# A change to a kernel

A Trainium2 kernel in raw Bass. Each change is traced through the code before it is run; then its result is given, and at the end why.

## The inputs

From the reference program:

~~~python
D_MODEL = 2048
BATCH = 1
SEQ = 256
DEPTH = 1
DEC_BATCH = 1
DEC_SEQ = 256
PAST_LEN = 128
RET_HEADS = 8
RET_DK = 128
RET_DV = 128
RET_QK = RET_HEADS * RET_DK
RET_WIDTH = RET_HEADS * RET_DV
CHUNK = 128
DIFF_HEADS = 8
DIFF_DQK = 64
DIFF_DV = 128
DIFF_QK = DIFF_HEADS * 2 * DIFF_DQK
DIFF_WIDTH = DIFF_HEADS * DIFF_DV
Q_BLOCK = 128
MIX_WIDTH = RET_WIDTH + DIFF_WIDTH
P_IN = 2 * RET_QK + 2 * RET_WIDTH + 2 * DIFF_QK + DIFF_WIDTH
PEER_HEADS = 8
PEER_NKEYS = 128
PEER_N = PEER_NKEYS * PEER_NKEYS
PEER_QDIM = 256
PEER_TOPK = 16
TOKEN_BLOCK = 128
EPS = 1e-6
kernel_name = "hybrid_retention_diffattn_peer_encoder"
_drawn_inputs = setup_inputs
def setup_inputs(seed: int = 0) -> dict:
    key = jax.random.key(seed)
    ks = jax.random.split(key, 32)
    f32 = jnp.float32
    nrm = lambda k, shape, s: jax.random.normal(k, shape, f32) * s
    base_logit = jnp.log(2.0 ** (5.0 + jnp.arange(RET_HEADS, dtype=f32)) - 1.0)
    return {
        "x_prompt": nrm(ks[0], (BATCH, SEQ, D_MODEL), 1.0),
        "x_sample": nrm(ks[1], (DEC_BATCH, DEC_SEQ, D_MODEL), 1.0),
        "c_prompt": nrm(ks[2], (BATCH, D_MODEL), 1.0),
        "c_sample": nrm(ks[3], (DEC_BATCH, D_MODEL), 1.0),
        "ada_w": nrm(ks[4], (DEPTH, D_MODEL, 6 * D_MODEL), 0.5 * D_MODEL ** -0.5),
        "ada_b": nrm(ks[5], (DEPTH, 6 * D_MODEL), 0.02),
        "mix_pre_w": 1.0 + nrm(ks[6], (DEPTH, D_MODEL), 0.02),
        "mix_post_w": 1.0 + nrm(ks[7], (DEPTH, D_MODEL), 0.02),
        "ffn_pre_w": 1.0 + nrm(ks[8], (DEPTH, D_MODEL), 0.02),
        "ffn_post_w": 1.0 + nrm(ks[9], (DEPTH, D_MODEL), 0.02),
        "w_in": nrm(ks[10], (DEPTH, D_MODEL, P_IN), D_MODEL ** -0.5),
        "w_out": nrm(ks[11], (DEPTH, MIX_WIDTH, D_MODEL), MIX_WIDTH ** -0.5),
        "ret_decay_fwd": base_logit[None] + nrm(ks[12], (DEPTH, RET_HEADS), 0.1),
        "ret_decay_bwd": base_logit[None] + nrm(ks[13], (DEPTH, RET_HEADS), 0.1),
        "ret_gn_w": 1.0 + nrm(ks[14], (DEPTH, RET_WIDTH), 0.02),
        "diff_lambda_q1": nrm(ks[15], (DEPTH, DIFF_DQK), 0.1),
        "diff_lambda_k1": nrm(ks[16], (DEPTH, DIFF_DQK), 0.1),
        "diff_lambda_q2": nrm(ks[17], (DEPTH, DIFF_DQK), 0.1),
        "diff_lambda_k2": nrm(ks[18], (DEPTH, DIFF_DQK), 0.1),
        "diff_subln_w": 1.0 + nrm(ks[19], (DEPTH, DIFF_DV), 0.02),
        "peer_w_query": nrm(ks[20], (DEPTH, D_MODEL, PEER_HEADS * PEER_QDIM), D_MODEL ** -0.5),
        "peer_sub_keys": nrm(ks[21], (DEPTH, PEER_HEADS, 2, PEER_NKEYS, PEER_QDIM // 2), (PEER_QDIM // 2) ** -0.5),
        "peer_u": nrm(ks[22], (DEPTH, PEER_N, D_MODEL), D_MODEL ** -0.5),
        "peer_v": nrm(ks[23], (DEPTH, PEER_N, D_MODEL), D_MODEL ** -0.5),
    }
def setup_inputs(seed=0):
    import zlib
    import numpy as np
    out = dict(_drawn_inputs(seed))
    spreads = {}
    factors = {'ffn_post_w': 8.0, 'ret_gn_w': 2.908}
    for name, (base, spread) in spreads.items():
        noise = np.random.default_rng([zlib.crc32(name.encode()), seed]).standard_normal(out[name].shape)
        drawn = base * np.exp(spread * noise) if base else spread * noise
        out[name] = __import__('jax').numpy.asarray(drawn.astype(out[name].dtype))
    for name, factor in factors.items():
        out[name] = (out[name] * factor).astype(out[name].dtype)
    return out
~~~

## The kernel

This version passes the check below. Parts that the changes do not touch are left out, as marked.

~~~python
import math
import numpy as np
P = 128
D = 2048
KD = D // P
SEQ = 256
GROUPS = 2
TPG = SEQ // P
NT = GROUPS * TPG
T = NT * P
HEADS = 8
QUARTERS = (0, 16, 48, 88, 128)
DQK = 64
# ... lines 14 to 19 left out
CHUNKS = (0, 1, 10, 2, 3, 11, 12, 4, 5, 13, 6, 7, 14, 8, 9, 15)
LATE = 3 * KD
HEAD_COLS = LATE // 8
PIECE = D // 2
# ... lines 24 to 27 left out
WT = KD * P
WV = KD // 4 * 3 * P
EPS = 1e-6
LAM_INIT = 0.8 - 0.6 * math.exp(-0.3 * 0)
PEER_HEADS = 8
NKEYS = 128
# ... lines 34 to 81 left out
def build_program(nc, x, ct, c_rows, ada_w, ada_wd, ada_wt, ada_b, rows, w_t, w_v, w_o, w_q, keys_t, decay, lams, post1, pre2, post2,
# ... lines 83 to 89 left out
    with ExitStack() as ctx:
# ... lines 91 to 110 left out
        x_sb = big_x[:, :].rearrange("p (t d) -> p t d", t=NT)
        h_hi = rounded("h_hi", H0, [P, KD, T])
        h_lo = rounded("h_lo", M0, [P, KD, T])
        w_raw = placed("w_raw", W0, [P, 2, WT])
        w_high = rounded("w_high", W0 + 2 * WT, [P, 2, WT])
        w_low = rounded("w_low", W0 + 4 * WT, [P, 2, WT])
# ... lines 117 to 131 left out
        dist = take(2 * 384).rearrange("p (s u) -> p s u", s=2)
# ... lines 133 to 144 left out
        lam_in = take(4 * DQK).rearrange("p (v d) -> p v d", v=4)
        silu_r, silu_re = (take(P)[0:GROUPS * KD, :] for _ in range(2))
        half_ring = [big_w[:, a:a + 2 * WT].rearrange("p (k n) -> p k n", n=NB) for a in (4 * WT, 0, 2 * WT)]
        junk_a = big_w[:, 6 * WT:6 * WT + D]
# ... lines 149 to 233 left out
        ss_x = take(8)
# ... lines 235 to 237 left out
        silu_e = take(2 * KD)
        lg_all = take(2 * HEADS)
        lg_t = [take(2 * HEADS) for _ in range(3)]
        lg_h = take(2)
        lam_dot = take(4)
        lam = take(2)
# ... lines 244 to 250 left out
        iota = sbuf("iota", [P, NKEYS])
        iota16 = iota[:, 0:TOPK]
# ... lines 253 to 270 left out
        silu_w = [placed(f"silu_w{g}", a, [P, D])[:, :] for g, a in enumerate((SM, SM + 5 * D))]
        col_ring_w = placed("col_ring_w", SM + D, [P, 2, PIECE])
# ... lines 273 to 279 stand in the diff
            dlog dtab ret_s ret_pd ret_v ret_n dif_s dif_sd dif_m dif_e dif_c dif_t dif_te dif_v dif_sq dif_n out_t out_te
            mix_hi mix_lo mix_lo_p mod2 wo_half wo_mm wo_ev coef_in coef o_sq x2_in x2_rest x1 x1_sq diag row_in h2 h2tr h2tr_ev h2tr_dv
# ... lines 282 to 286 left out
        S = {n: semaphore("s_" + n) for n in names}
        block = ctx.enter_context(nc.Block())
        def wait(eng, name, value):
            if not isinstance(value, int) or value > 0:
# ... lines 291 to 299 left out
        def _(sp):
# ... lines 301 to 307 stand in the diff
                wait(sp, "half_done", n - 2)
                sp.dma_start(half_ring[n % 3], ada_w[n]).then_inc(S[f"half_in{n % 3}"], 16)
            def dot_load(n):
# ... lines 311 to 321 stand in the diff
            for g in range(GROUPS):
                sp.dma_start(silu_a[:, g, :], silu_d[g:g + 1, :].partition_broadcast(P)).then_inc(S["silu_in"], 16)
            dot_load(0)
            dot_load(1)
            half_load(2)
            half_load(3)
            dot_load(2)
            dot_load(3)
            half_load(4)
            half_load(5)
            dot_load(4)
            dot_load(5)
            half_load(6)
            half_load(7)
            dot_load(6)
            dot_load(7)
            half_load(8)
            dot_load(8)
            half_load(9)
            dot_load(9)
            def piece_load(h, n):
                wait(sp, "w_low", 8 * h + n - 1)
                if n < 4:
                    sp.dma_start(w_raw[:, n % 2, :], w_t[ds(h, 1), n].rearrange("a p k c -> p (a k c)")).then_inc(S[f"w_in{n % 2}"], 16)
                else:
                    sp.dma_start(w_raw[:, n % 2, 0:WV], w_v[ds(h, 1), n - 4].rearrange("a p k c -> p (a k c)"))\
                        .then_inc(S[f"w_in{n % 2}"], 16)
            def col_load(h, n):
                if not (isinstance(h, int) and h == 0 and n < 4):
# ... lines 351 to 357 left out
            def head_loads(h, first=False, second=False, last=False):
                for n in range(8):
                    if n == 0 and not first:
# ... lines 361 to 367 stand in the diff
                        mix_store(h - 2)
# ... lines 369 to 372 left out
            piece_load(0, 0)
# ... lines 374 to 379 stand in the diff
                sp.dma_start(mod_bias[g * LATE:(g + 1) * LATE, :], ada_b[0, 2 * D:5 * D].rearrange("(c p) -> c p", p=P))\
                    .then_inc(S["bias_in"], 16)
            sp.dma_start(rows2[0:2 * KD, :], ada_b[0, 3 * D:5 * D].rearrange("(c p) -> c p", p=P)).then_inc(S["bias_in"], 16)
            sp.dma_start(rows2[2 * KD:3 * KD, :], pre2[0].rearrange("(c p) -> c p", p=P)).then_inc(S["bias_in"], 16)
# ... lines 384 to 389 stand in the diff
            with sp.Fori(2, HEADS - 1) as h:
# ... lines 391 to 394 left out
            def wo_load(b, half):
                wait(sp, "w_low", 8 * HEADS + 2 * b + half - 1)
# ... lines 397 to 400 left out
            sp.wait_ge(S["proj"], 8 * HEADS)
# ... lines 402 to 412 left out
            def mod_row(dst, g, v, name):
                sp.dma_start(dst, mod_d[g:g + 1, v * D:(v + 1) * D].partition_broadcast(P)).then_inc(S[name], 16)
            sp.wait_ge(S["out_te"], 2 * HEADS)
            sp.dma_start(post1_sb, post1.partition_broadcast(P)).then_inc(S["coef_in"], 16)
            for g in range(GROUPS):
                mod_row(gate1_sb[g], g, 2, "coef_in")
            for g in range(GROUPS):
                sp.dma_start(silu_w[g], silu_d[g:g + 1, :].partition_broadcast(P)).then_inc(S["silu_w"], 16)
# ... lines 421 to 441 left out
            sp.dma_start(pre2_row, pre2.partition_broadcast(P)).then_inc(S["row_in"], 16)
# ... lines 443 to 517 left out
            for k in range(EARLY - 1, UNITS):
# ... lines 519 to 524 left out
                if kind == "up" and n == NKEYS - 1:
                    sp.dma_start(post2_sb, post2.partition_broadcast(P)).then_inc(S["fin_in"], 16)
                    for g in range(GROUPS):
                        sp.dma_start(gate2_sb[g], mod_d[g:g + 1, 5 * D:6 * D].partition_broadcast(P)).then_inc(S["fin_in"], 16)
# ... lines 529 to 538 left out
        def _(pe):
            mm = nc.tensor.matmul
            def ada_half(n):
# ... lines 542 to 544 left out
                for k in range(KD // 2):
                    kk = n % 2 * KD // 2 + k
                    last = mm(bank(j % 2)[0:GROUPS, :], silu_c[:, kk * GROUPS:(kk + 1) * GROUPS], half_ring[n % 3][:, k, :],
# ... lines 548 to 555 left out
            def x_turn(*ns):
                for n in ns:
                    wait(pe, "h_tmp", n - 3)
                    k = CHUNKS[n]
                    for t in range(NT):
# ... lines 561 to 567 stand in the diff
            ada_half(1)
            pe.wait_ge(S["cols_ev"], 1)
# ... lines 570 to 591 left out
            def split_products(b, parts, start, stop):
                (a_hi, a_lo), (b_hi, b_lo) = parts
# ... lines 594 to 611 stand in the diff
                            wait(pe, "proj_ev", 8 * h + t + 1)
                        for kk in range(KD // 4):
                            k = (n - 4) * KD // 4 + kk
                            c, toks = slice(kk * 3 * P, (kk + 1) * 3 * P), slice(t * P, (t + 1) * P)
                            last = split_products(bank(t)[:, 0:3 * P], ((h_hi[:, k, toks], h_lo[:, k, toks]),
                                                                        (w_high[:, r, c], w_low[:, r, c])), k == 0, k == KD - 1)
                        if n == 7:
                            last.then_inc(S["proj_v"], 1)
                if n < 7:
                    last.then_inc(S["proj"], 1)
                else:
                    wait(pe, "proj_v", NT * h + NT)
                    pe.sem_inc(S["proj"], 1)
            def ret_scores(a, g):
                wait(pe, "proj_ev", 8 * a + 2)
                wait(pe, "out_te", 2 * (a - 1) + g + 1)
                for s in range(TPG):
                    last = mm(bank(4 + g)[:, s * SEQ:(s + 1) * SEQ], k_t[:, (g * TPG + s) * P:(g * TPG + s + 1) * P],
                              q_t[:, g * SEQ:(g + 1) * SEQ], start=True, stop=True)
                last.then_inc(S["ret_s"], 1)
            def dif_scores(a, u):
# ... lines 633 to 639 left out
                for t in range(g * TPG, (g + 1) * TPG):
                    last = mm(b[:, t % TPG * SEQ:(t % TPG + 1) * SEQ], dq_t[m * DQK:(m + 1) * DQK, t * P:(t + 1) * P],
# ... lines 642 to 661 left out
            def dif_values(a, u):
# ... lines 663 to 668 left out
                for s in range(TPG):
                    last = mm(bank(6 + u % 2)[:, 0:P], attn_t[:, u, s, :], vd[:, g * TPG + s, 1, :],
                              start=s == 0, stop=s == TPG - 1)
                last.then_inc(S["dif_v"], 1)
            def out_transposes(a, w):
# ... lines 674 to 679 left out
                for t in range(NT):
                    last = nc.tensor.transpose(bank(4 + w)[:, t * P:(t + 1) * P], src[:, t, :], ident[:, :])
# ... lines 682 to 688 stand in the diff
                        for u in units:
                            f(a, u)
# ... lines 691 to 711 left out
            def wo_part(t, r, half, kks):
                for kk in kks:
                    n, c, toks = half * KD // 2 + kk, slice(kk * WOC, (kk + 1) * WOC), slice(t * P, (t + 1) * P)
                    k = K_ORDER[n]
                    last = split_products(bank(4 * r + t)[:, 0:WOC], ((mix_hi[:, k, toks], mix_lo[:, k, toks]),
                                                                      (w_high[:, half, c], w_low[:, half, c])), n == 0, n == KD - 1)
                return last
            def wo_block(b, r):
                for half in range(2):
                    wait(pe, "w_low", 8 * HEADS + 2 * b + half + 1)
# ... lines 722 to 751 left out
            pe.wait_ge(S["w_low"], 8 * HEADS + 1)
# ... lines 753 to 758 left out
            pe.wait_ge(S["w_low"], 8 * HEADS + 2)
# ... lines 760 to 899 left out
            for t, (at, n) in enumerate(STORES):
# ... lines 901 to 906 left out
                if t == 2:
                    pe.wait_ge(S["pick_x"], 1)
                    pe.wait_ge(S["gr_used"], 2 * DOTS)
                    for b in range(4):
                        last = mm(psum[n:P, y0 + b * NB:y0 + (b + 1) * NB], pick_x, acc_x[:, b * NB:(b + 1) * NB], start=True, stop=True)
                last.then_inc(S["yt_done"], 1)
# ... lines 913 to 925 stand in the diff
            def row_evacuate(j):
                act.wait_ge(S["half_done"], 2 * j + 2)
                wait(act, "row_t", j)
                acti(mod_row, bank(j % 2)[0:GROUPS, :], ACT.Copy).then_inc(S["ada_ev"], 1)
                act.wait_ge(S["row_t"], j + 1)
                wait(act, "mod_b", j - 1)
                acti(raw1[:, j % 2], bank(3)[:, 0:4 * GROUPS].rearrange("p (r c g) -> p r c g", r=2, c=2), ACT.Copy)\
                    .then_inc(S["ada_ev"], 1)
            def modulate(*ns):
                for n in ns:
                    k = CHUNKS[n]
                    if k < 2 * ROW_BLOCKS:
                        act.wait_ge(S["mod_b"], k // 2 + 1)
                    else:
                        act.wait_ge(S["mod_p"], k - 2 * ROW_BLOCKS + 1)
                    act.wait_ge(S["xtr"], n + 1)
                    wait(act, "h_low", n - 1)
                    for g in range(GROUPS):
                        last = acti(h_tmp[:, n % 2, g * SEQ:(g + 1) * SEQ], bank(4 + n % 4)[:, g * SEQ:(g + 1) * SEQ], ACT.Identity,
                                    scale=scale1[:, k, g:g + 1], bias=shift1[:, k, g:g + 1])
                    last.then_inc(S["h_tmp"], 1)
# ... lines 947 to 953 stand in the diff
            modulate(0, 1, 2)
            row_evacuate(1)
            modulate(3, 4, 5)
            row_evacuate(2)
            modulate(6, 7, 8)
            row_evacuate(3)
            modulate(9, 10, 11)
            def split_high(h, n):
                wait(act, f"w_in{n % 2}", 16 * (4 * h + n // 2 + 1))
                wait(act, "proj", 8 * h + n - 1)
                w = WT if n < 4 else WV
                acti(w_high[:, n % 2, 0:w], w_raw[:, n % 2, 0:w], ACT.Copy).then_inc(S["w_high"], 1)
            def decay_exp(a):
                act.wait_ge(S["dlog"], a + 1)
                wait(act, "ret_pd", 2 * a)
                acti(decay_tab, decay_log, ACT.Exp).then_inc(S["dtab"], 1)
            def evacuate(h, n):
                if n < 4:
                    wait(act, "proj", 8 * h + n + 1)
                else:
                    wait(act, "proj_v", NT * h + n - 3)
                if n < 4:
                    wait(act, "ret_s" if n < 2 else "dif_s", 2 * h if n < 2 else 4 * h)
                    dst = (k_t, q_t, dk_t, dq_t)[n]
                    acti(dst, bank(n), ACT.Copy, scale=P ** -0.5 if n == 0 else 1.0).then_inc(S["proj_ev"], 1)
                else:
# ... lines 980 to 986 left out
                    acti(e_g[:, t, :], v[:, 1, :], ACT.Exp, scale=-1.0).then_inc(S["proj_ev"], 1)
            def soft_exp(a, u):
                wait(act, "dif_m", 4 * a + u // TPG * TPG + 2)
                for m in range(2):
                    last = acti(soft[:, u, m, :], soft[:, u, m, :], ACT.Exp, bias=nmax[:, u, m:m + 1],
                                accum_out=esum[:, u, m:m + 1])
# ... lines 993 to 1002 left out
            def out_evacuate(a, w):
# ... lines 1004 to 1006 left out
                scale = sub_w if w else cols[:, ds(GN + a, 1)]
                acti(mix_out_sb[:, w, :], bank(4 + w), ACT.Copy, scale=scale).then_inc(S["out_te"], 1)
            def head_step(h, a, last=False):
                def split(*ns):
                    if h is not None:
                        for n in ns:
                            if n < 8:
                                split_high(h, n)
                            elif not last:
                                split_high(h + 1, n - 8)
                def p(*ns):
                    if h is not None:
                        for n in ns:
                            evacuate(h, n)
                def step(f, *units):
                    if a is not None:
                        for u in units:
                            f(a, u)
                if a is not None:
# ... lines 1026 to 1043 left out
                p(4, 5, 6, 7)
                step(out_evacuate, 0, 1)
# ... lines 1046 to 1055 stand in the diff
                head_step(h, h - 1)
            head_step(HEADS - 1, HEADS - 2, last=True)
            def wo_high(b, half):
# ... lines 1059 to 1061 left out
                acti(w_high[:, half, :], w_raw[:, half, :], ACT.Copy).then_inc(S["w_high"], 1)
            def mix_high(w):
                act.wait_ge(S["mix_in"], 32)
                act.wait_ge(S["col_used"], HEADS * PIECES)
                ks = slice(w * HEADS, (w + 1) * HEADS - 1)
                acti(mix_hi[:, ks, :], mix_t[:, ks, :], ACT.Copy).then_inc(S["mix_hi"], 1)
            a = HEADS - 1
            decay_exp(a)
            act.wait_ge(S["proj"], 8 * HEADS)
# ... lines 1071 to 1086 left out
            for w in range(2):
                k = w * HEADS + a
                act.wait_ge(S["out_t"], 2 * a + w + 1)
                acti(mix_t[:, k, :], bank(4 + w), ACT.Copy, scale=sub_w if w else cols[:, GN + a:GN + a + 1]).then_inc(S["out_te"], 1)
                act.wait_ge(S["out_te"], 2 * a + w + 1)
                acti(mix_hi[:, k, :], mix_t[:, k, :], ACT.Copy).then_inc(S["mix_hi"], 1)
            for b in range(D // WOC):
                if b + 1 < D // WOC:
                    wo_high(b + 1, 0)
                for t in range(NT):
                    act.wait_ge(S["wo_mm"], b * NT + t + 1)
                    wait(act, "o_sq", b * NT + t - 3)
                    acti(junk_o[:, t, :], bank(4 * (b % 2) + t)[:, 0:WOC], ACT.Square, accum_out=ss_part[:, t, b:b + 1]).then_inc(S["o_sq"], 1)
                if b + 1 < D // WOC:
                    wo_high(b + 1, 1)
            def x1_square(t):
                act.wait_ge(S["x1"], t + 1)
                acti(x_t[t], o_sb[:, t, :], ACT.Square, accum_out=ss_x[:, 4 + t:5 + t]).then_inc(S["x1_sq"], 1)
            def h2_evacuate(t, kks):
                for kk in kks:
                    act.wait_ge(S["h2tr"], 4 * t + kk + 1)
                    for j in range(4):
                        k = 4 * kk + j
                        last = acti(h2_t[:, k, t * P:(t + 1) * P], bank(4 * (t % 2) + kk)[:, j * P:(j + 1) * P], ACT.Identity,
                                    scale=scale2_cols[:, t // TPG, k:k + 1], bias=shift2_cols[:, t // TPG, k:k + 1])
# ... lines 1112 to 1117 left out
            def query_evacuate(hd, m):
                wait(act, "q_mm", 2 * hd + m + 1)
                wait(act, "sc_mm", 2 * (hd - 1) + m + 1)
                acti(qt_sb[:, m, :], bank(m), ACT.Copy).then_inc(S["q_ev"], 1)
            def unit_high(k):
# ... lines 1123 to 1125 left out
                acti(raw_hi[:, k % 2, :], raw_ring[:, k % RAW, :], ACT.Copy).then_inc(S["un_hi"], 1)
            def up_gelu(k, b):
# ... lines 1128 to 1130 left out
                acti(kept(b) if b < EARLY else gelu_sb[:, b % 2, :], bank(b % 2)[:, 0:ND], ACT.Gelu).then_inc(S["gelu"], 1)
            def w_high_part(b):
                wait(act, "gated", b + 1)
                acti(w_hi[:, slot_of(b), :], kept(b) if b < EARLY else gelu_sb[:, b % 2, :], ACT.Copy).then_inc(S["w_hi"], 1)
# ... lines 1135 to 1141 left out
            for hd in range(PEER_HEADS):
                for m in range(2):
                    query_evacuate(hd, m)
                if hd == 0:
                    acti(h2_hi[:, :, :], h2_t[:, :, D0:D0 + ND], ACT.Copy).then_inc(S["h2_hi"], 1)
# ... lines 1147 to 1149 left out
            for k in range(PRE - 1):
                unit_high(k + 2)
                up_gelu(k, k)
                if k == 2:
                    act.wait_ge(S["gl_in"], 1)
                    acti(gates_e, gates_e, ACT.Exp).then_inc(S["gl_exp"], 1)
            unit_high(PRE + 1)
            act.wait_ge(S["bs_t"], 1)
            acti(by_slot[:, :, :], psum[:, 4 * NB:7 * NB].rearrange("p (v n) -> p v n", v=3)[:, :, 0:ND], ACT.Copy).then_inc(S["bs_ev"], 1)
# ... lines 1159 to 1177 left out
            for k in range(EARLY + 1, UNITS):
# ... lines 1179 to 1187 left out
                if k == TURN:
                    act.wait_ge(S["gr_used"], DOTS)
                    acti(hid_all, hid_all, ACT.Gelu).then_inc(S["hid_gelu"], 1)
            act.wait_ge(S["gr_used"], 2 * DOTS)
            for t in range(NT):
# ... lines 1193 to 1196 left out
                acti(gather_ring[:, 2, :], y, ACT.Square, accum_out=ss_out[:, t:t + 1]).then_inc(S["sq_done"], 1)
        @block.vector
        def _(dve):
            vec = nc.vector
            chain = [0]
            def link(ins):
                chain[0] += 1
                ins.then_inc(S["dve"], 1)
                dve.wait_ge(S["dve"], chain[0])
# ... lines 1206 to 1222 left out
            dve.wait_ge(S["silu_e"], 1)
            link(vec.tensor_scalar(silu_e, silu_e, 1.0, None, ALU.add))
            link(vec.reciprocal(silu_e, silu_e))
            vec.tensor_tensor(silu_c, silu_c, silu_e, ALU.mult).then_inc(S["silu"], 1)
            dve.wait_ge(S["silu_e"], 2)
# ... lines 1228 to 1260 stand in the diff
                vec.tensor_scalar(diag1[:, t, :], ident[:, :], rstd_x[:, t:t + 1], None, ALU.mult).then_inc(S["diag"], 1)
            def columns(k, shift_raw, scale_raw):
                vec.tensor_scalar(shift1[:, k, :], shift_raw, bias1[:, 0, k:k + 1], None, ALU.add)
                return vec.tensor_scalar(scale1[:, k, :], scale_raw, bias1[:, 1, k:k + 1], cols[:, PRE1 + k:PRE1 + k + 1], ALU.add, ALU.mult)
            def row_columns(j):
                dve.wait_ge(S["ada_ev"], 2 * j + 2)
                for c in range(2):
                    last = columns(2 * j + c, raw1[:, j % 2, 0, c, :], raw1[:, j % 2, 1, c, :])
                last.then_inc(S["mod_b"], 1)
            def dot_piece(n):
                piece, j, r = piece_ring[n % 3], n // 2 % 2, n % 2
                dve.wait_ge(S[f"col_in{n % 3}"], 16 * (n // 3 + 1))
                link(vec.tensor_tensor_reduce(out=junk_a, in0=piece, in1=silu_a[:, 0, :], scale=1.0, scalar=0.0, op0=ALU.mult,
                                              op1=ALU.add, accum_out=dots1[:, j, r, 0:1]))
                vec.tensor_tensor_reduce(out=piece, in0=piece, in1=silu_a[:, 1, :], scale=1.0, scalar=0.0, op0=ALU.mult,
                                         op1=ALU.add, accum_out=dots1[:, j, r, 1:2]).then_inc(S["pc_used"], 1)
                dve.wait_ge(S["pc_used"], n + 1)
            def dot_columns(m):
                columns(2 * ROW_BLOCKS + m, dots1[:, m % 2, 0, :], dots1[:, m % 2, 1, :]).then_inc(S["mod_p"], 1)
            row_columns(0)
# ... lines 1281 to 1292 stand in the diff
                link(vec.tensor_copy(lg_h, lg_all[:, ds(2 * a, 2)]))
                link(vec.tensor_scalar(decay_log, dist[:, 1, :], lg_h[:, 1:2], None, ALU.mult))
                vec.scalar_tensor_tensor(decay_log, dist[:, 0, :], lg_h[:, 0:1], decay_log, ALU.mult, ALU.add).then_inc(S["dlog"], 1)
# ... lines 1296 to 1303 left out
            def dif_soft(a, u, link):
                g, m = groups_of(u)
                units = slice(g * TPG, (g + 1) * TPG)
# ... lines 1307 to 1313 left out
            def dif_combine(a, u, link):
                wait(dve, "dif_e", 4 * a + u + 1)
                wait(dve, "dif_t", 4 * (a - 1) + u + 1)
                link(vec.reciprocal(coef[:, u, :], esum[:, u, :]))
                vec.tensor_scalar(coef[:, u, 1:2], coef[:, u, 1:2], lam[:, 0:1], None, ALU.mult)
# ... lines 1319 to 1351 left out
            def late_piece(n, w, silu, place, part, used):
# ... lines 1353 to 1355 left out
                vec.tensor_tensor_reduce(out=products, in0=w, in1=silu[0], scale=1.0, scalar=0.0, op0=ALU.mult, op1=ALU.add,
                                         accum_out=mod_part[:, half, 0, c:c + 1]).then_inc(S["col_a"], 1)
                wait(dve, "col_a", used + 1)
                vec.tensor_tensor_reduce(out=w, in0=w, in1=silu[1], scale=1.0, scalar=0.0, op0=ALU.mult, op1=ALU.add,
                                         accum_out=mod_part[:, half, 1, c:c + 1]).then_inc(S["col_used"], 1)
            def late_pieces(h, pieces):
                for n in pieces:
                    half, place = n % 2, n % 4
                    silu = [silu_b[:, g, half * PIECE:(half + 1) * PIECE] for g in range(GROUPS)]
# ... lines 1365 to 1369 left out
            def head_step(h, a, link):
                def step(f, *units):
                    if a is not None:
                        for u in units:
                            f(a, u, link)
                def late(*pieces):
                    if h is not None:
                        late_pieces(h, pieces)
                def gates_of(*tiles):
                    if h is not None:
# ... lines 1380 to 1387 left out
                if a is not None:
# ... lines 1389 to 1397 left out
                if h is not None:
                    late_sums(h, link)
                    decay_logs(h, link)
            def plain(ins, alone=False):
                link(ins)
            dve.wait_ge(S["rows_in"], 48)
            head_step(0, None, plain)
            head_step(1, 0, plain)
            PER_HEAD = 1 + 8 + (3 + RSQRT + 1) + 2 * (1 + RSQRT) + 8 + 2
            with dve.Fori(2, HEADS) as h:
# ... lines 1408 to 1429 left out
            def mix_low(ks, n):
                dve.wait_ge(S["mix_hi"], n)
                vec.tensor_tensor(mix_lo[:, ks, :], mix_t[:, ks, :], mix_hi[:, ks, :].bitcast(f32), ALU.subtract)\
# ... lines 1433 to 1435 left out
            mix_low(slice(0, HEADS - 1), 1)
# ... lines 1437 to 1462 left out
            def o_root(first):
                tiles = slice(first, first + 2)
                dve.wait_ge(S["o_sq"], LAST * NT + first + 2)
# ... lines 1466 to 1474 left out
            def x1_root(first):
                dve.wait_ge(S["x1_sq"], first + 2)
# ... lines 1477 to 1546 left out
            for hd in range(PEER_HEADS):
                route_head(hd)
                if hd == 0:
                    dve.wait_ge(S["h2_hi"], 1)
                    vec.tensor_tensor(h2_lo[:, :, :], h2_t[:, :, D0:D0 + ND], h2_hi[:, :, :].bitcast(f32), ALU.subtract)\
# ... lines 1552 to 1559 left out
            dve.wait_ge(S["route"], PEER_HEADS)
            by_head, by_head_e = (a.rearrange("p t (h k) -> p (t h) k", k=TOPK) for a in (gates, gates_e))
# ... lines 1562 to 1567 stand in the diff
            hot_d = cand.rearrange("p t (k i) -> p t k i", k=TOPK)
            link(vec.tensor_tensor(hot_d, last_f[:, 1].unsqueeze(3).to_broadcast(pairs),
# ... lines 1570 to 1575 left out
            link(vec.reciprocal(sums, sums))
# ... lines 1577 to 1582 left out
            for n, t in enumerate((0, NT - 1)):
# ... lines 1584 to 1588 left out
            for n in range(NGROUP):
                wait(dve, "g_mm", n - 3)
                shape = [P, GROUP, NKEYS]
                vec.tensor_tensor(hot[:, n % 4, 0, :, :], iota[:, :].unsqueeze(1).to_broadcast(shape),
                                  by_slot[:, 0, n * GROUP:(n + 1) * GROUP].unsqueeze(2).to_broadcast(shape), ALU.is_equal)
                for x in range(GROUP):
                    c = n * GROUP + x
                    last = vec.tensor_scalar(hot[:, n % 4, 1, x, :], iota[:, :], by_slot[:, 1, c:c + 1], by_slot[:, 2, c:c + 1],
# ... lines 1597 to 1609 left out
            def w_low_part(b):
                wait(dve, "w_hi", b + 1)
                vec.tensor_tensor(w_lo[:, slot_of(b), :], kept(b) if b < EARLY else gelu_sb[:, b % 2, :],
                                  w_hi[:, slot_of(b), :].bitcast(f32), ALU.subtract).then_inc(S["w_lo"], 1)
# ... lines 1614 to 1623 left out
            def dot(n):
# ... lines 1625 to 1629 left out
                vec.tensor_tensor_reduce(out=ring, in0=ring, in1=h2a if own else h2x, scale=1.0, scalar=0.0,
                                         op0=ALU.mult, op1=ALU.add, accum_out=hid_all[:, c:c + 1]).then_inc(S["gr_used"], 1)
# ... lines 1632 to 1693 left out
        def _(pool):
            def head_low(h, n):
                wait(pool, "w_high", 8 * h + n + 1)
                w = WT if n < 4 else WV
                nc.gpsimd.tensor_tensor(w_low[:, n % 2, 0:w], w_raw[:, n % 2, 0:w], w_high[:, n % 2, 0:w].bitcast(f32), ALU.subtract)\
                    .then_inc(S["w_low"], 1)
            def h_low_part(*ns):
                for n in ns:
                    pool.wait_ge(S["h_high"], n + 1)
# ... lines 1703 to 1714 stand in the diff
                for n in range(8):
                    head_low(h, n)
            def wo_low(b, half, pieces):
                wait(pool, "w_high", 8 * HEADS + 2 * b + half + 1)
                w = WT // pieces
                for n in range(pieces):
                    c = slice(n * w, (n + 1) * w)
                    last = nc.gpsimd.tensor_tensor(w_low[:, half, c], w_raw[:, half, c], w_high[:, half, c].bitcast(f32), ALU.subtract)
                last.then_inc(S["w_low"], 1)
# ... lines 1724 to 1726 left out
            for k in range(HEADS, 2 * HEADS - 1):
                nc.gpsimd.tensor_tensor(mix_lo[:, k, :], mix_t[:, k, :], mix_hi[:, k, :].bitcast(f32), ALU.subtract).then_inc(S["mix_lo_p"], 1)
# ... lines 1729 to 1734 stand in the diff
                ins.then_inc(S["pool"], 1)
                pool.wait_ge(S["pool"], steps[0])
            for hd in range(PEER_HEADS):
# ... lines 1738 to 1741 left out
                for m in range(2 if hd < PEER_HEADS - 1 else 1):
                    link(nc.gpsimd.tensor_tensor(onehot, part_f[:, m].unsqueeze(3).to_broadcast(pairs),
                                                 iota16.unsqueeze(1).unsqueeze(1).to_broadcast(pairs), ALU.subtract))
# ... lines 1745 to 1762 left out
_INS = ["x", "ct", "c_rows", "ada_w", "ada_wd", "ada_wt", "ada_b", "rows", "w_t", "w_v", "w_o", "w_q", "keys_t", "decay", "lams", "post1", "pre2", "post2",
        "u_t", "v_t", "u_tab", "v_tab", "ident", "dist", "alibi", "iota"]
def constants():
    s = np.arange(P)[:, None]
    rel = np.arange(384)[None, :] - P - s
    dist = np.stack([np.maximum(rel, 0), np.maximum(-rel, 0)], 1).astype(np.float32)
# ... lines 1769 to 1772 left out
    return {"ident": np.eye(P, dtype=np.float32), "dist": dist, "alibi": alibi,
            "iota": np.tile(np.arange(NKEYS, dtype=np.float32), (P, 1))}
# ... lines 1775 to 1824 left out
~~~

## The check

Each version is built for the chip and then run in the instruction-level simulator with its race detector on. The run must end, and the outputs must be finite and agree with the reference within bounds. A version can fail by a data race, a semaphore race, a deadlock, NaN or inf, wrong values, a read of memory that it has not written, or a refusal by the build. The simulator fills memory that was never written with NaN and refuses most reads of bytes that still belong to an earlier tile.

## Change 1, to the kernel above

~~~diff
--- before.py
+++ after.py
@@ -273,7 +273,7 @@
         psum = ctx.enter_context(nc.psum_tensor("ps_all", [P, 8 * NB], f32))
         def bank(i):
             return psum[:, i * NB:(i + 1) * NB]
-        names = """consts rows_in x_in sumsq silu_e silu colsT cols_ev lg_e lg_rdy
+        names = """consts rows_in iota_in x_in sumsq silu_e silu colsT cols_ev lg_e lg_rdy
             silu_rows silu_out silu_in col_in0 col_in1 col_in2 col_in3 col_a col_used late_cols late_t late_row late_out bias_in silu_w gate2_cols gate2_t gate2_bias gate2_row gate2_out
             half_in0 half_in1 half_in2 half_done ada_ev row_t mod_b mod_p pc_used xtr h_tmp h_high h_low
             w_in0 w_in1 w_high w_low mix_out mix_in alibi_in proj proj_v proj_ev gate
@@ -301,7 +301,6 @@
             sp.dma_start(silu_c, ct).then_inc(S["consts"], 16)
             sp.dma_start(silu_r, c_rows).then_inc(S["consts"], 16)
             sp.dma_start(ident[:, :], ident_c).then_inc(S["consts"], 16)
-            sp.dma_start(iota[:, :], iota_c).then_inc(S["consts"], 16)
             sp.dma_start(cols_in[0:2 * KD, :], ada_b[0, 0:2 * D].rearrange("(c p) -> c p", p=P)).then_inc(S["consts"], 16)
             sp.dma_start(cols_in[2 * KD:N_COLS, :], rows).then_inc(S["consts"], 16)
             def half_load(n):
@@ -311,11 +310,9 @@
                 wait(sp, "pc_used", n - 2)
                 sp.dma_start(piece_ring[n % 3], ada_wd[n]).then_inc(S[f"col_in{n % 3}"], 16)
             half_load(0)
-            sp.dma_start(lg_all, decay.partition_broadcast(P)).then_inc(S["rows_in"], 16)
-            sp.dma_start(lam_in, lams.partition_broadcast(P)).then_inc(S["rows_in"], 16)
+            half_load(1)
             sp.wait_ge(S["silu_rows"], 1)
             sp.dma_start(silu_d.rearrange("g (k p) -> (g k) p", p=P), silu_r).then_inc(S["silu_out"], 16)
-            half_load(1)
             for t in range(NT):
                 sp.dma_start(x_sb[:, t, :], x[t * P:(t + 1) * P, :]).then_inc(S["x_in"], 16)
             sp.wait_ge(S["silu_out"], 16)
@@ -361,7 +358,8 @@
                         wait(sp, "dif_sd", 4 * (h - 1))
                         sp.dma_start(alibi, alibi_c[ds(h - 1, 1)].rearrange("a p t k -> p (a t) k")).then_inc(S["alibi_in"], 16)
                     if n < 6:
-                        piece_load(h, n + 2)
+                        if not first or n > 1:
+                            piece_load(h, n + 2)
                     elif not last:
                         piece_load(h + 1, n - 6)
                     if n == 1 and not first and not second:
@@ -374,6 +372,10 @@
             dot_load(10)
             dot_load(11)
             piece_load(0, 1)
+            sp.dma_start(lg_all, decay.partition_broadcast(P)).then_inc(S["rows_in"], 16)
+            sp.dma_start(lam_in, lams.partition_broadcast(P)).then_inc(S["rows_in"], 16)
+            sp.dma_start(iota[:, :], iota_c).then_inc(S["iota_in"], 16)
+            piece_load(0, 2)
             sp.wait_ge(S["pc_used"], DOT_PIECES)
             sp.dma_start(dist, dist_c).then_inc(S["rows_in"], 16)
             for g in range(GROUPS):
@@ -384,6 +386,7 @@
             sp.wait_ge(S["xtr"], KD)
             for g in range(GROUPS):
                 sp.dma_start(silu_b[:, g, :], silu_d[g:g + 1, :].partition_broadcast(P)).then_inc(S["silu_in"], 16)
+            piece_load(0, 3)
             sp.wait_ge(S["silu_in"], 64)
             head_loads(0, first=True)
             head_loads(1, second=True)
@@ -561,7 +564,7 @@
                         last = mm(bank(4 + n % 4)[:, t * P:(t + 1) * P], x_sb[:, t, k * P:(k + 1) * P], diag1[:, t, :],
                                   start=True, stop=True)
                     last.then_inc(S["xtr"], 1)
-            pe.wait_ge(S["consts"], 96)
+            pe.wait_ge(S["consts"], 80)
             nc.tensor.transpose(bank(3)[:, 0:N_COLS], cols_in[0:N_COLS, :], ident[0:N_COLS, 0:N_COLS]).then_inc(S["colsT"], 1)
             pe.wait_ge(S["silu"], 1)
             ada_half(0)
@@ -594,18 +597,30 @@
                 mm(b, a_hi, b_hi, start=start, stop=False)
                 mm(b, a_hi, b_lo, start=False, stop=False)
                 return mm(b, a_lo, b_hi, start=False, stop=stop)
+            def first_project():
+                pe.wait_ge(S["w_high"], 1)
+                for i, k in enumerate(CHUNKS[:-1]):
+                    pe.wait_ge(S["h_low"], i + 1)
+                    c = slice(k * P, (k + 1) * P)
+                    mm(bank(0), w_high[:, 0, c], h_hi[:, k, :], start=i == 0, stop=False)
+                    mm(bank(0), w_high[:, 0, c], h_lo[:, k, :], start=False, stop=False)
+                pe.wait_ge(S["w_low"], 1)
+                for k in CHUNKS[:-1]:
+                    mm(bank(0), w_low[:, 0, k * P:(k + 1) * P], h_hi[:, k, :], start=False, stop=False)
+                k = CHUNKS[-1]
+                c = slice(k * P, (k + 1) * P)
+                pe.wait_ge(S["h_low"], KD)
+                split_products(bank(0), ((w_high[:, 0, c], w_low[:, 0, c]), (h_hi[:, k, :], h_lo[:, k, :])), False, True)\
+                    .then_inc(S["proj"], 1)
             def project(h, n):
                 wait(pe, "w_low", 8 * h + n + 1)
                 r = n % 2
                 if n < 4:
                     wait(pe, "gate", 4 * (h - 1) + n + 1)
-                    first = isinstance(h, int) and h == 0 and n == 0
-                    for i, k in enumerate(CHUNKS if first else range(KD)):
-                        if first:
-                            pe.wait_ge(S["h_low"], i + 1)
+                    for k in range(KD):
                         c = slice(k * P, (k + 1) * P)
                         last = split_products(bank(n), ((w_high[:, r, c], w_low[:, r, c]), (h_hi[:, k, :], h_lo[:, k, :])),
-                                              i == 0, i == KD - 1)
+                                              k == 0, k == KD - 1)
                 else:
                     for t in range(NT):
                         if n == 4:
@@ -682,7 +697,9 @@
                 last.then_inc(S["out_t"], 1)
             def head_step(h, a):
                 def p(n):
-                    if h is not None:
+                    if a is None and n == 0:
+                        first_project()
+                    elif h is not None:
                         project(h, n)
                 def step(f, *units):
                     if a is not None:
@@ -913,13 +930,9 @@
         @block.scalar
         def _(act):
             acti = nc.scalar.activation
-            act.wait_ge(S["consts"], 96)
+            act.wait_ge(S["consts"], 80)
             acti(silu_e, silu_c, ACT.Exp, scale=-1.0).then_inc(S["silu_e"], 1)
             acti(silu_re, silu_r, ACT.Exp, scale=-1.0).then_inc(S["silu_e"], 1)
-            act.wait_ge(S["lg_e"], 1)
-            acti(lg_t[0], lg_t[0], ACT.Exp, scale=-1.0).then_inc(S["lg_e"], 1)
-            act.wait_ge(S["lg_e"], 3)
-            acti(lam_dot[:, 0:2], lam_dot[:, 0:2], ACT.Exp).then_inc(S["lg_e"], 1)
             act.wait_ge(S["colsT"], 1)
             acti(bias1, bank(3)[:, 0:2 * KD].rearrange("p (r k) -> p r k", r=2), ACT.Copy)
             acti(cols[:, PRE1:SUB + 1], bank(3)[:, 2 * KD:N_COLS], ACT.Copy).then_inc(S["cols_ev"], 1)
@@ -947,7 +960,7 @@
                     act.wait_ge(S["h_tmp"], n + 1)
                     acti(h_hi[:, k, :], h_tmp[:, n % 2, :], ACT.Copy).then_inc(S["h_high"], 1)
             row_evacuate(0)
-            for t in range(NT):
+            for t in range(2):
                 act.wait_ge(S["x_in"], 16 * NT)
                 wait(act, "sumsq", t)
                 acti(psum[:, 4 * NB:8 * NB], x_sb[:, t, :], ACT.Square, accum_out=ss_x[:, t:t + 1]).then_inc(S["sumsq"], 1)
@@ -1046,10 +1059,14 @@
                 split(9)
             act.wait_ge(S["half_done"], 9)
             split_high(0, 0)
+            split_high(0, 1)
+            modulate(12)
             row_evacuate(4)
-            modulate(12, 13, 14)
-            split_high(0, 1)
-            modulate(15)
+            modulate(13, 14, 15)
+            act.wait_ge(S["lg_e"], 1)
+            acti(lg_t[0], lg_t[0], ACT.Exp, scale=-1.0).then_inc(S["lg_e"], 1)
+            act.wait_ge(S["lg_e"], 3)
+            acti(lam_dot[:, 0:2], lam_dot[:, 0:2], ACT.Exp).then_inc(S["lg_e"], 1)
             head_step(0, None)
             head_step(1, 0)
             with act.Fori(2, HEADS - 1) as h:
@@ -1228,33 +1245,14 @@
             link(vec.tensor_scalar(silu_re, silu_re, 1.0, None, ALU.add))
             link(vec.reciprocal(silu_re, silu_re))
             vec.tensor_tensor(silu_r, silu_r, silu_re, ALU.mult).then_inc(S["silu_rows"], 1)
-            dve.wait_ge(S["rows_in"], 32)
-            e, z, q = lg_t
-            link(vec.tensor_scalar(e, lg_all, -1.0, None, ALU.mult))
-            vec.tensor_tensor(e, e, lg_all, ALU.max).then_inc(S["lg_e"], 1)
-            dve.wait_ge(S["lg_e"], 2)
-            link(vec.tensor_scalar(z, e, 2.0, None, ALU.add))
-            link(vec.reciprocal(z, z))
-            link(vec.tensor_tensor(z, z, e, ALU.mult))
-            link(vec.tensor_tensor(q, z, z, ALU.mult))
-            link(vec.tensor_scalar(e, q, 1.0 / 17, 1.0 / 15, ALU.mult, ALU.add))
-            for n in (13, 11, 9, 7, 5, 3, 1):
-                link(vec.tensor_tensor(e, e, q, ALU.mult))
-                link(vec.tensor_scalar(e, e, 1.0 / n, None, ALU.add))
-            link(vec.tensor_tensor(e, e, z, ALU.mult))
-            link(vec.tensor_scalar(lg_all, lg_all, 0.0, None, ALU.min))
-            link(vec.scalar_tensor_tensor(lg_all, e, -2.0, lg_all, ALU.mult, ALU.add))
-            for n in range(2):
-                last = vec.tensor_tensor_reduce(out=lam_in[:, 2 * n, :], in0=lam_in[:, 2 * n, :], in1=lam_in[:, 2 * n + 1, :],
-                                                scale=1.0, scalar=0.0, op0=ALU.mult, op1=ALU.add, accum_out=lam_dot[:, n:n + 1])
-            last.then_inc(S["lg_e"], 1)
-            dve.wait_ge(S["lg_e"], 4)
-            link(vec.tensor_tensor(lam[:, 0:1], lam_dot[:, 1:2], lam_dot[:, 0:1], ALU.subtract))
-            vec.tensor_scalar(lam[:, 0:1], lam[:, 0:1], -LAM_INIT, None, ALU.add).then_inc(S["lg_rdy"], 1)
             dve.wait_ge(S["cols_ev"], 1)
             link(vec.tensor_scalar(sub_w, cols[:, SUB:SUB + 1], 1.0 - LAM_INIT, None, ALU.mult))
             link(vec.tensor_scalar(bias1[:, 1, :], bias1[:, 1, :], 1.0, None, ALU.add))
-            dve.wait_ge(S["sumsq"], NT)
+            for t in range(2, NT):
+                dve.wait_ge(S["x_in"], 16 * NT)
+                link(vec.tensor_tensor_reduce(out=junk_a, in0=x_sb[:, t, :], in1=x_sb[:, t, :], scale=1.0, scalar=0.0, op0=ALU.mult,
+                                              op1=ALU.add, accum_out=ss_x[:, t:t + 1]))
+            dve.wait_ge(S["sumsq"], 2)
             link(vec.tensor_scalar(nt_a[:, 0:NT], ss_x[:, 0:NT], 1.0 / D, EPS, ALU.mult, ALU.add))
             rsqrt(link, rstd_x[:, 0:NT], nt_a[:, 0:NT], nt_y[:, 0:NT], nt_b[:, 0:NT])
             for t in range(NT):
@@ -1281,12 +1279,36 @@
             dve.wait_ge(S["silu_in"], 32)
             for m in range(DOT_CHUNKS):
                 dot_piece(2 * m)
-                if m == 1:
-                    row_columns(1)
+                if m == 4:
+                    row_columns(3)
                 dot_piece(2 * m + 1)
                 dot_columns(m)
-                if m in (2, 3, 4):
+                if m in (1, 2):
                     row_columns(m)
+            row_columns(4)
+            dve.wait_ge(S["rows_in"], 32)
+            e, z, q = lg_t
+            link(vec.tensor_scalar(e, lg_all, -1.0, None, ALU.mult))
+            vec.tensor_tensor(e, e, lg_all, ALU.max).then_inc(S["lg_e"], 1)
+            dve.wait_ge(S["lg_e"], 2)
+            link(vec.tensor_scalar(z, e, 2.0, None, ALU.add))
+            link(vec.reciprocal(z, z))
+            link(vec.tensor_tensor(z, z, e, ALU.mult))
+            link(vec.tensor_tensor(q, z, z, ALU.mult))
+            link(vec.tensor_scalar(e, q, 1.0 / 17, 1.0 / 15, ALU.mult, ALU.add))
+            for n in (13, 11, 9, 7, 5, 3, 1):
+                link(vec.tensor_tensor(e, e, q, ALU.mult))
+                link(vec.tensor_scalar(e, e, 1.0 / n, None, ALU.add))
+            link(vec.tensor_tensor(e, e, z, ALU.mult))
+            link(vec.tensor_scalar(lg_all, lg_all, 0.0, None, ALU.min))
+            link(vec.scalar_tensor_tensor(lg_all, e, -2.0, lg_all, ALU.mult, ALU.add))
+            for n in range(2):
+                last = vec.tensor_tensor_reduce(out=lam_in[:, 2 * n, :], in0=lam_in[:, 2 * n, :], in1=lam_in[:, 2 * n + 1, :],
+                                                scale=1.0, scalar=0.0, op0=ALU.mult, op1=ALU.add, accum_out=lam_dot[:, n:n + 1])
+            last.then_inc(S["lg_e"], 1)
+            dve.wait_ge(S["lg_e"], 4)
+            link(vec.tensor_tensor(lam[:, 0:1], lam_dot[:, 1:2], lam_dot[:, 0:1], ALU.subtract))
+            vec.tensor_scalar(lam[:, 0:1], lam[:, 0:1], -LAM_INIT, None, ALU.add).then_inc(S["lg_rdy"], 1)
             def decay_logs(a, link):
                 wait(dve, "dtab", a)
                 dve.sem_inc(S["spare"], 1)
@@ -1562,6 +1584,7 @@
             heads_all = [P, NT * PEER_HEADS, TOPK]
             vec.tensor_tensor(by_head_e, by_head, by_head[:, :, 0:1].to_broadcast(heads_all), ALU.subtract).then_inc(S["gl_in"], 1)
             unit_low(3)
+            dve.wait_ge(S["iota_in"], 16)
             hd, pairs = PEER_HEADS - 1, [P, NT, TOPK, TOPK]
             link(vec.tensor_copy(last_f[:, 0], top_i[:, hd % 2, 1]))
             link(vec.tensor_copy(last_f[:, 1], part_u[:, hd % 2, 1]))
@@ -1703,12 +1726,11 @@
                     k = CHUNKS[n]
                     nc.gpsimd.tensor_tensor(h_lo[:, k, :], h_tmp[:, n % 2, :], h_hi[:, k, :].bitcast(f32), ALU.subtract)\
                         .then_inc(S["h_low"], 1)
-            h_low_part(*range(12))
+            h_low_part(*range(13))
             pool.wait_ge(S["half_done"], HALVES)
             head_low(0, 0)
-            h_low_part(12, 13, 14)
+            h_low_part(13, 14, 15)
             head_low(0, 1)
-            h_low_part(15)
             for n in range(2, 8):
                 head_low(0, n)
             with pool.Fori(1, HEADS) as h:
@@ -1729,6 +1751,7 @@
             for b in range(1, D // WOC):
                 for half in range(2):
                     wo_low(b, half, 2)
+            pool.wait_ge(S["iota_in"], 16)
             steps = [0]
             def link(ins):
                 steps[0] += 1
~~~

### Trace

1. The hunks in order.
 - Names: `iota_in` is added.
 - SP start: the iota load leaves `consts`, and the `lg_all`/`lam_in` loads (`rows_in`) leave. `half_load(1)` moves up.
 - `head_loads(0, first=True)`: skips `piece_load` for n=0,1 (pieces 2,3).
 - SP after `piece_load(0, 1)`: gains the `lg_all`, `lam_in` and iota loads plus `piece_load(0, 2)`, all ahead of the `pc_used` wait and the `dist` load. `piece_load(0, 3)` follows `silu_b`.
 - PE: `consts` 96 becomes 80. `first_project` on bank 0 replaces the special case in `project`.
 - ACT: `consts` 80, two squares instead of four, `split_high(0, 1)` and `modulate(12)` before `row_evacuate(4)`, and the `lg_e` exponentials after `modulate(15)`.
 - DVE: sums of squares for t=2,3 into `junk_a`, `row_columns` moved, the decay/lambda block moved behind the dot loop, an `iota_in` wait.
 - Pool: `h_low_part(*range(13))`, then `head_low(0, 0)`, 13..15, `head_low(0, 1)`; an `iota_in` wait.

2. `consts`. The remaining printed loads are `silu_c`, `silu_r`, `ident` and two into `cols_in`, which is 5*16 = 80; the old 96 was six. Both waits ask for the full total. Iota now counts on its own semaphore: one DMA, 16, full total, with waits on DVE and Pool. It stays in its own `sbuf("iota", ...)`, so no other tile's bytes are involved. The count is consistent.

3. Squares. ACT writes `ss_x` columns 0,1 with `sumsq` reaching 2, and DVE writes columns 2,3 through `link`. DVE waits `x_in` 64 (all four loads) and then `sumsq` 2. The reader of `ss_x[:, 0:NT]` follows all four writes. `junk_a` is `big_w` from 6*WT, past the three half-ring regions, which end at 6*WT. Later `dot_piece` writes to it are on DVE behind linked instructions. The PSUM junk write in banks 4..7 still precedes the `sumsq` 2 wait, which precedes `diag`.

4. DVE/ACT order in the modulation. DOT_CHUNKS = 16 - 2*5 = 6, as CHUNKS shows k=10..15 by dots. `modulate(3,4,5)` needs `mod_b` 2 and `mod_p` 2; DVE runs `row_columns(1)` after m=1. `modulate(6,7,8)` needs `mod_p` 3 and `mod_b` 3, given at m=2. `modulate(9,10,11)` needs `mod_p` 4 and `mod_b` 4; `row_columns(3)` sits inside m=4, after piece 8. Piece 8 is loaded once `pc_used` is 6. `row_evacuate(3)` needs `mod_b` 2 only. There is no cycle here. `row_columns(4)` comes after the loop and needs `ada_ev` 10, after ACT's `modulate(12)`, whose k=14 needs `mod_p` 5, given at m=4. That also resolves.

5. `modulate(12)` now waits for `xtr` 13 before `row_evacuate(4)`. Could PE wait for `ada_ev` 9 first? The order of PE's `x_turn` calls is in the omitted lines, so no cycle can be shown.

6. `split_high(0, 1)` writes `w_high` slot 1, elements 3*WT..4*WT, which is part of half 8's buffer (8 % 3 = 2). ACT waits `half_done` 9 just before. The source wait is `w_in1` 16, from `piece_load(0, 1)`. That follows `dot_load(10)` and `dot_load(11)`, which need `pc_used` 8 and 9. Pieces 0..8 need nothing later from ACT, so this closes.

7. `piece_load(0, 2)` waits `w_low` 1, so slot 0 of `w_raw` has been read by ACT (`w_high` 1) and Pool. `w_low` 1 comes after `h_low` 13, `half_done` 10 and `w_high` 1; none of these needs an SP load behind this point. `piece_load(0, 3)` waits `w_low` 2. `head_loads` then starts at piece 4 with wait 3, so each piece is loaded exactly once.

8. `first_project`. The first matmul starts bank 0 and clears its bits; chunks i=0..14 add high and low terms, then the `w_low` terms for the same 15 chunks. Chunk 15 adds all three and stops. That is 48 products, as before. `w_low` slot 0 is read behind `w_low` 1, and `h_low` is waited per chunk. It ends with `proj` 1, matching `project(0, 0)`.

9. The `rows_in` waits. SP now issues:
 `sp.dma_start(lg_all, ...).then_inc(S["rows_in"], 16)`
 `sp.dma_start(lam_in, ...).then_inc(S["rows_in"], 16)`
 then iota, `piece_load(0, 2)`, `sp.wait_ge(S["pc_used"], DOT_PIECES)`, and `sp.dma_start(dist, dist_c).then_inc(S["rows_in"], 16)`. The total is 48. DVE waits `dve.wait_ge(S["rows_in"], 32)`. Is `dist` still kept behind that wait?

10. Formerly DVE passed the 32 wait before its first `dot_piece`, so `pc_used` could reach 12 only after both early rows had landed, and `dist` could not count toward 32. Now the wait follows the whole dot loop and `row_columns(4)`. The SP gate needs `pc_used` 12, which DVE raises with `dot_piece(11)`, before it reaches the wait. SP's other gate, `w_low` 1, depends on halves, `h_low` and `w_high`, none of which waits `rows_in`. So `dist` may be in flight while `lg_all` or `lam_in` is still unfinished.

11. Worked values: `lg_all` gives 16, `dist` gives 16, the sum is 32, and DVE passes with `lam_in` unlanded. Partial counts of all three can also add to 32. Does issue order on SP exclude this? The Trainium skill's page "DMA: Bandwidth & Descriptors" says completion is not FIFO per issuing engine, and that two DMAs in flight sharing one semaphore can meet a wait meant for the earlier one. SP has no wait on `rows_in` between them. The suspicion stands: the wait for 32 can be met by different increments, and `lam_in`/`lg_all` are then read unordered with their loads.

12. Remaining `lg_e` chain: DVE 1, ACT 2, DVE 3, ACT 4. ACT reaches it after `modulate(15)`, whose `mod_p` 6 precedes the block on DVE. No cycle.

13. Weighing: the unseen PE order in step 5 is only a possibility. The `rows_in` threshold follows from printed lines on every schedule, since nothing orders the `dist` increment with the 32 wait. A benign timing might still give right values, but a race detector that works from ordering should report it as a semaphore race before any value is compared. The forecast is a failure by semaphore race on `rows_in`.

Verdict before the run: it fails with a semaphore race (chance of passing: 8 in 100).

### Result

The version failed with a semaphore race.

~~~text
SemaphoreRace: SP (I-163) increments semaphore 101:s_rows_in from 32 to 48 and is not ordered after DVE (I-13807)'s wait for it >= 32, which can be met by SP (I-157) (incremented it to 16), SP (I-158) (incremented it to 32) and also by SP (I-158) (incremented it to 32) and this update: on hardware the wait may pass after either.
~~~

## Trying a fix

Step 10 found this fault. SP I-157 and I-158 are the `lg_all` and `lam_in` loads, I-163 is the `dist` load, and DVE I-13807 is the moved wait for 32. The `dist` load must be ordered after both earlier increments.

~~~diff
--- before.py
+++ after.py
@@ -378,4 +378,5 @@
             piece_load(0, 2)
             sp.wait_ge(S["pc_used"], DOT_PIECES)
+            sp.wait_ge(S["rows_in"], 32)
             sp.dma_start(dist, dist_c).then_inc(S["rows_in"], 16)
             for g in range(GROUPS):
~~~

SP now issues `dist` only after `rows_in` has reached 32 through the two early loads, so its increment is ordered after those that DVE's wait counts. Those loads wait for nothing behind them on SP, so no cycle arises, and the total stays 48. The remaining risk is a hidden second fault, chiefly the unseen PE order around `modulate(12)` and `row_evacuate(4)`, or an early DVE read of `iota`. Both look less likely than a pass. Chance of passing: 86 in 100.

The patched version passed the check.

The run bears out that ordering `dist` behind both early increments cures the race; the patched version was not run on a chip. The moves of the change stay. What is given up is an overlap: `dist` and every SP load behind it now wait until `lg_all` and `lam_in` have landed. Raising DVE's moved wait from 32 to 48 is another place to mend, and was not run.

## Why change 1 failed

A wait for loads to land, below the full total of a semaphore shared by several DMAs, is safe only if each uncounted increment is ordered after the wait, or after the increments that it counted. The message reports an increment that is not ordered after the wait and can help to meet it. The Trainium skill's page "DMA: Bandwidth & Descriptors" describes the same hazard on a chip: early engine completions of a later DMA can fill the count for an earlier one. Before the change, DVE passed its wait before its first `dot_piece`, and `dist` waited for `pc_used` 12, so its increment was ordered after the wait. A chip could read stale `lg_all` or `lam_in`; how often was not run.

The trace in hindsight. Steps 9 to 11 decided it. The message pairs I-158 with `dist`, while step 11 worked `lg_all` with `dist` as its example; it covered the mix of all three and named both buffers as exposed.

Step 4 is false in "`row_evacuate(3)` needs `mod_b` 2 only": it also waits for `half_done` 8, `row_t` 3 and then `row_t` 4. The cycle check does not change.

Step 5 stayed open on left-out `x_turn` calls. The patched version keeps that order and its run ended, so no deadlock occurs there in the simulator.

To carry over. When a wait on a semaphore shared by several DMAs is moved later, check whether a later load on that semaphore was held back only by progress the waiting engine makes after the wait; if that progress now comes first, a threshold below the full total can be met by the wrong loads.
